# A change to a kernel

A Trainium2 kernel in Tile. Each change is traced through the code before it is run; then its result is given, and at the end why.

## The inputs

From the reference program:

~~~python
D_MODEL = 1024
BATCH = 1
SEQ = 1024
DEPTH = 2
N_MIXERS = 2
EXPAND = 2
D_INNER = EXPAND * D_MODEL
A_CHUNK = 128
A_GROUPS = 8
A_GROUP_DIM = D_INNER // A_GROUPS
B_HEADDIM = 64
B_HEADS = D_INNER // B_HEADDIM
B_GROUPS = 8
B_HEADS_PER_GROUP = B_HEADS // B_GROUPS
B_STATE = 128
B_CONV = 4
B_CHUNK = 128
B_GN = B_GROUPS * B_STATE
B_CONV_DIM = D_INNER + 2 * B_GN
B_IN_DIM = D_INNER + B_CONV_DIM + B_HEADS
N_A_LAYERS = (DEPTH + 1) // N_MIXERS
N_B_LAYERS = DEPTH // N_MIXERS
NORM_EPS = 1e-6
LN_EPS = 1e-5
kernel_name = "hybrid_sgu_ssd_interleaved"
_drawn_inputs = setup_inputs
def setup_inputs(seed: int = 0) -> dict:
    key = jax.random.key(seed)
    ks = jax.random.split(key, 20)
    f32 = jnp.float32
    nA, nB = N_A_LAYERS, N_B_LAYERS
    x = jax.random.normal(ks[0], (BATCH, SEQ, D_MODEL), f32)
    norm_w = 1.0 + 0.02 * jax.random.normal(ks[1], (DEPTH, D_MODEL), f32)
    final_norm_w = 1.0 + 0.02 * jax.random.normal(ks[2], (D_MODEL,), f32)
    a_w_in = jax.random.normal(ks[3], (nA, D_MODEL, 3 * D_INNER), f32) * D_MODEL ** -0.5
    a_ln_w = 1.0 + 0.02 * jax.random.normal(ks[4], (nA, D_INNER), f32)
    a_ln_b = 0.02 * jax.random.normal(ks[5], (nA, D_INNER), f32)
    a_w_s = jax.random.normal(ks[6], (nA, A_GROUPS, A_CHUNK, A_CHUNK), f32) * A_CHUNK ** -0.5
    a_b_s = 1.0 + 0.1 * jax.random.normal(ks[7], (nA, A_GROUPS, A_CHUNK), f32)
    a_w_out = jax.random.normal(ks[8], (nA, D_INNER, D_MODEL), f32) * D_INNER ** -0.5
    b_w_in = jax.random.normal(ks[9], (nB, D_MODEL, B_IN_DIM), f32) * D_MODEL ** -0.5
    b_conv_w = jax.random.normal(ks[10], (nB, B_CONV, B_CONV_DIM), f32) * B_CONV ** -0.5
    b_conv_b = 0.02 * jax.random.normal(ks[11], (nB, B_CONV_DIM), f32)
    dt0 = jnp.exp(jax.random.uniform(ks[12], (nB, B_HEADS), f32, np.log(1e-3), np.log(1e-1)))
    b_dt_bias = dt0 + jnp.log(-jnp.expm1(-dt0))
    b_a_log = jnp.log(jax.random.uniform(ks[13], (nB, B_HEADS), f32, 1.0, 16.0))
    b_d_skip = 1.0 + 0.1 * jax.random.normal(ks[14], (nB, B_HEADS), f32)
    b_norm_w = 1.0 + 0.02 * jax.random.normal(ks[15], (nB, D_INNER), f32)
    b_w_out = jax.random.normal(ks[16], (nB, D_INNER, D_MODEL), f32) * D_INNER ** -0.5
    return {"x": x, "norm_w": norm_w, "final_norm_w": final_norm_w,
            "a_w_in": a_w_in, "a_ln_w": a_ln_w, "a_ln_b": a_ln_b, "a_w_s": a_w_s, "a_b_s": a_b_s,
            "a_w_out": a_w_out,
            "b_w_in": b_w_in, "b_conv_w": b_conv_w, "b_conv_b": b_conv_b, "b_dt_bias": b_dt_bias,
            "b_a_log": b_a_log, "b_d_skip": b_d_skip, "b_norm_w": b_norm_w, "b_w_out": b_w_out}
def setup_inputs(seed=0):
    import zlib
    import numpy as np
    out = dict(_drawn_inputs(seed))
    spreads = {}
    factors = {'final_norm_w': 2.783,
     'a_ln_w': 7.191,
     'a_ln_b': 6.761,
     'b_conv_b': 3.19,
     'b_norm_w': 4.342}
    for name, (base, spread) in spreads.items():
        noise = np.random.default_rng([zlib.crc32(name.encode()), seed]).standard_normal(out[name].shape)
        drawn = base * np.exp(spread * noise) if base else spread * noise
        out[name] = __import__('jax').numpy.asarray(drawn.astype(out[name].dtype))
    for name, factor in factors.items():
        out[name] = (out[name] * factor).astype(out[name].dtype)
    return out
~~~

## The kernel

This version passes the check below. Parts that the changes do not touch are left out, as marked.

~~~python
from contextlib import ExitStack, nullcontext
import concourse.bass as bass
import concourse.tile as tile
from concourse import mybir
from concourse.masks import make_identity
from concourse._compat import with_exitstack
F32 = mybir.dt.float32
F32R = mybir.dt.float32r
AF = mybir.ActivationFunctionType
ALU = mybir.AluOpType
PSUM = bass.MemoryType.PSUM
DRAM = bass.MemoryType.DRAM
P = 128
T = 1024
D = 1024
DI = 2048
# ... lines 17 to 19 left out
G = 8
NH = 32
NORM_EPS = 1e-6
# ... lines 23 to 45 left out
):
# ... lines 47 to 50 left out
    b_w_in, b_w_out = b_w_in[0], b_w_out[0]
    cst = ctx.enter_context(tc.tile_pool(name="cst", bufs=1))
    sb = ctx.enter_context(tc.tile_pool(name="sb", bufs=1))
    psum = ExitStack()
    ctx.enter_context(psum)
    ps = [psum.enter_context(tc.tile_pool(name="ps", bufs=1, space=PSUM))]
    dr = ctx.enter_context(tc.tile_pool(name="dr", bufs=1, space=DRAM))
    def s8(shape, name, dt=F32):
        return sb.tile(shape, dt, name=name, tag="s8", bufs=16)
    def q4(shape, name):
        return sb.tile(shape, F32, name=name, tag="q4", bufs=6)
    def k2(shape, name, dt=F32):
        return sb.tile(shape, dt, name=name, tag="k2", bufs=4)
    def k1(shape, name):
        return sb.tile(shape, F32, name=name, tag="k1", bufs=3)
    def tiny(shape, name):
        return sb.tile(shape, F32, name=name, tag="tiny", bufs=8)
    def wr(shape, name="wr"):
        return sb.tile(shape, F32, name=name, tag="wr", bufs=4)
    def wh(shape):
        return sb.tile(shape, F32R, name="wh", tag="wh", bufs=3)
    def wl(shape):
        return sb.tile(shape, F32R, name="wl", tag="wl", bufs=3)
    def acc(name):
        return ps[0].tile([P, 512], F32, name=name, tag="acc", bufs=6)
    def acc2(name):
        return ps[0].tile([P, 2, 512], F32, name=name, tag="acc2", bufs=2)
    n_sm = [2]
    def sm(name):
        return ps[0].tile([P, 512], F32, name=name, tag="sm", bufs=n_sm[0])
# ... lines 81 to 83 left out
        ps[0] = psum.enter_context(tc.tile_pool(name=name, bufs=1, space=PSUM))
    def split(hi, lo, src, eng=None, sign=1.0):
# ... lines 86 to 89 left out
        return (eng or nc.vector).tensor_tensor(out=lo, in0=src, in1=hi.bitcast(F32), op=ALU.subtract)
    def load_raw(srcs, kt):
        raw = wr([P, kt, sum(s.shape[1] for s in srcs)])
        o = 0
        for s in srcs:
            w = s.shape[1]
            nc.sync.dma_start(out=raw[:, :, o:o + w], in_=s.rearrange("(k p) n -> p k n", p=P))
            o += w
        return raw
    def load_w(srcs, kt):
        raw = load_raw(srcs, kt)
        hi, lo = wh(raw.shape), wl(raw.shape)
        split(hi, lo, raw)
        return hi, lo
    def mm3(o, l, r, start, stop, more=False):
        kw = dict(skip_group_check=more)
        nc.tensor.matmul(out=o, lhsT=l[0], rhs=r[0], start=start, stop=False, **kw)
        nc.tensor.matmul(out=o, lhsT=l[0], rhs=r[1], start=False, stop=False, **kw)
        nc.tensor.matmul(out=o, lhsT=l[1], rhs=r[0], start=False, stop=stop, **kw)
    def rsqrt_a(v, n, rows=P):
        r = tiny([P, 8], "rr")[:rows, :n]
        nc.gpsimd.tensor_tensor(r, v, mhalf[:rows, :n], ALU.pow)
        return r
    def rsqrt_b(dst, v, r, n, rows=P):
        u = tiny([P, 8], "ru")[:rows, :n]
        if n == 1:
            nc.vector.scalar_tensor_tensor(u, r, v, r, ALU.mult, ALU.mult)
        else:
            nc.vector.tensor_tensor(u, r, r, ALU.mult)
            nc.vector.tensor_tensor(u, u, v, ALU.mult)
        nc.vector.tensor_scalar(u, u, -0.5, 1.5, ALU.mult, ALU.add)
        nc.vector.tensor_tensor(dst, r, u, ALU.mult)
    def rsqrt(dst, src, scale, eps, n, rows=P):
# ... lines 123 to 130 left out
    nc.gpsimd.affine_select(out=mask, in_=ones, pattern=[[1, P]], compare_op=ALU.is_ge,
                            fill=0.0, base=0, channel_multiplier=-1)
# ... lines 133 to 139 left out
    class Block:
        def __init__(self, H, W, token_major, done, eng=nc.vector, cols=256):
            self.H, self.W, self.token_major, self.done, self.eng = H, W, token_major, done, eng
            self.cols, self.units = cols, 2 if token_major else cols // P
            self.b, self.Y, self.acc, self.u, self.wide, self.t2 = {}, {}, {}, {}, False, None
            self.t4 = False
        def load(self, kh, j):
            self.b[kh, j] = load_raw(self.W(kh, j), 4)
        def add(self, dst, kh, j):
            o = 0
            for w in self.W(kh, j):
                n = w.shape[1]
                nc.gpsimd.dma_start(out=dst[:, :, o:o + n], in_=w.rearrange("(k p) n -> p k n", p=P),
                                    accum_op=ALU.add)
                o += n
        def sums_a(self):
            b12 = self.b[0, 1]
# ... lines 157 to 174 left out
        def sums(self):
            if self.t2 is None:
                b, TT = self.b, self.eng.tensor_tensor
                if self.wide:
                    t12 = s8([P, 2, 4, 256], "t12")
                    self.t1, self.t2 = t12[:, 0], t12[:, 1]
                else:
                    self.t1, self.t2 = q4([P, 4, self.cols], "t1"), q4([P, 4, self.cols], "t2")
                TT(out=self.t1, in0=b[0, 1], in1=b[0, 0], op=ALU.subtract)
                TT(out=self.t2, in0=b[1, 1], in1=self.t1, op=ALU.subtract)
        def prep(self, n, lo=None):
            b = self.b
            if self.eng is not None:
                self.sum_up(n)
            src = {1: b[0, 0], 2: b[1, 0], 4: b[1, 0], 7: b[0, 1], 3: b[1, 1]}.get(n)
            if src is None:
                src = self.t1 if n == 5 else self.t2
            h_, l_ = wh([P, 4, self.cols]), wl([P, 4, self.cols])
            split(h_, l_, src, lo)
            self.Y[n] = (h_, l_)
# ... lines 195 to 202 left out
        def mm(self, n, i, post=True, halves=(0, 1)):
# ... lines 204 to 226 left out
        def post(self, n, i, parts=(0, 1)):
# ... lines 228 to 242 left out
        def run(self, order=(1, 2, 6, 7, 4, 5, 3), behind={}, unit=None, lo=None):
# ... lines 244 to 257 left out
    def v_block(gp):
        def done(name, i, a, b):
# ... lines 260 to 267 left out
            t0 = th * 4 + 2 * i
# ... lines 269 to 271 left out
        def W(kh, j):
# ... lines 273 to 276 left out
    def head():
        blk = v_block(0)
        V, S, G = nc.vector, nc.scalar, nc.gpsimd
        TTv, TTg = V.tensor_tensor, G.tensor_tensor
        rows, F, TP, ss, rs = {}, {}, {}, {}, {}
# ... lines 282 to 314 left out
        def lo(name, t, src):
            h_, l_ = part(name, t)
# ... lines 317 to 319 left out
        def yhi(n, src, eng=S.copy):
            blk.Y[n] = (wh([P, 4, 256]), wl([P, 4, 256]))
            eng(out=blk.Y[n][0], in_=src)
        def ylo(n, src, eng=TTv):
            eng(out=blk.Y[n][1], in0=src, in1=blk.Y[n][0].bitcast(F32), op=ALU.subtract)
        def again(t):
            h_, l_ = part("A12", t)
# ... lines 327 to 333 left out
        def s4(t, eng=TTg):
            eng(out=F[t - 4][:, 1], in0=F[t - 4][:, 1], in1=F[t][:, 1], op=ALU.subtract)
        b = blk.b
        t1, t2 = q4([P, 4, 256], "t1"), q4([P, 4, 256], "t2")
        blk.t1, blk.t2 = t1, t2
# ... lines 339 to 345 left out
        for kh, j in ((0, 0), (1, 0), (0, 1), (1, 1)):
# ... lines 347 to 424 left out
        for kh, j in ((0, 0), (1, 0), (0, 1), (1, 1)):
# ... lines 426 to 454 left out
    bnw = lambda c, th: par[:, (160, 208)[th] + c:(161, 209)[th] + c]
    convb = lambda c: par[:, 176 + c:177 + c]
    for gp in range(G // 2):
# ... lines 458 to 461 left out
        if gp == 1:
            ws = q4([P, G, P], "ws")
            nc.sync.dma_start(out=ws, in_=a_w_s[0].rearrange("g t s -> t g s"))
            nc.gpsimd.affine_select(out=ws, in_=ws, pattern=[[0, G], [-1, P]], compare_op=ALU.is_ge,
                                    fill=0.0, base=0, channel_multiplier=1)
# ... lines 467 to 502 left out
    y_d, tail = [], []
    for g in range(G):
# ... lines 505 to 538 left out
        y_d.append(dr.tile([P, 2, T], F32, name=f"y_d{g}"))
        store = lambda: nc.gpsimd.dma_start(out=y_d[-1], in_=y)
        blk = Block(HS, lambda kh, j: [a_w_in[kh * 512:(kh + 1) * 512, j * DI + g * 256:j * DI + (g + 1) * 256]],
                    False, done_zu)
        if g < G - 1:
            blk.run(behind={6: normalize})
            for m in range(2):
                for th in range(2):
                    mix(m, th)
            store()
# ... lines 549 to 558 stand in the diff
            return self.u[{(0, 0): "u1", (0, 1): "u2", (1, 0): "c21", (1, 1): "u3"}[th, nb]]
        def row(self, th, tt, nb):
            return self.half(th, nb)[tt]
        def load_a(self, i, kh, c):
            if c % 2 == 0:
                self.A[i, kh, c // 2] = s8([P, 4, 512], "ya")
            raw = self.a(i, kh, c)
            g = 4 * kh + c
            src = self.src[g][:, :, i * 512:(i + 1) * 512]
# ... lines 568 to 574 stand in the diff
        def load_b(self, kh, nb, q):
            t = self.B[kh, nb, q] = s8([P, 4, 512], "wb")
            nc.sync.dma_start(out=t, in_=self.wv(kh, nb, q))
        def b12_plus(self, kh, q):
            t = self.B[0, 1, q]
            nc.scalar.mul(t, t, -1.0)
            nc.gpsimd.dma_start(out=t, in_=self.wv(kh, kh, q), accum_op=ALU.add)
        def a(self, i, kh, c):
            return self.A[i, kh, c // 2][:, 2 * (c % 2):2 * (c % 2) + 2, :]
        def b(self, kh, nb, c):
            return self.B[kh, nb, c // 2][:, 2 * (c % 2):2 * (c % 2) + 2, :]
        def prep(self, n, c):
            if (n, c) in self.ops:
                return
            self.fetch(n, c)
            A, B = self.a, self.b
# ... lines 591 to 611 stand in the diff
        def add(self, dst, src):
            nc.gpsimd.dma_start(out=dst, in_=src, accum_op=ALU.add)
        def sums(self, n, c):
            A, B = self.a, self.b
            if n == 2:
                self.add(A(0, 0, c), A(1, 1, c))
            elif n == 6:
# ... lines 619 to 643 stand in the diff
            if n == 4:
                t = s8([P, 4, 512], "u")
                self.u["c21"] = [t[:, k, :] for k in range(4)]
                for i in range(4):
# ... lines 648 to 658 stand in the diff
                    hook(n, c)
                X, Y = self.ops.pop((n, c))
                for i in range(4):
# ... lines 662 to 676 stand in the diff
            if c % 2 == 0:
                self.Y3.append((s8([P, 4, 512], "yh", F32R), s8([P, 4, 512], "yl", F32R)))
            s_ = slice(2 * (c % 2), 2 * (c % 2) + 2)
            split(self.Y3[-1][0][:, s_], self.Y3[-1][1][:, s_], self.b(1, 1, c))
        def prep_unit(self, i, eng=None):
            h_, l_ = wh([P, 8, P]), wl([P, 8, P])
            for q in range(2):
                s_ = slice(4 * q, 4 * q + 4)
                split(h_[:, s_], l_[:, s_], self.A[0, 1, q][:, :, i * P:(i + 1) * P], eng)
            self.ops[3, i] = h_, l_
        def last_mm(self, i):
            o = self.acc[3] = self.acc[5]
            Yh, Yl = zip(*self.Y3)
            if (3, i) not in self.ops:
                self.prep_unit(i)
            X = self.ops.pop((3, i))
# ... lines 693 to 695 left out
        def post(self, n, i):
# ... lines 697 to 711 left out
            if n in (2, 4, 5, 3):
                th, nb = {2: (0, 0), 4: (1, 0), 5: (1, 1), 3: (0, 1)}[n]
# ... lines 714 to 724 left out
        def square(self, th, tt, nb):
# ... lines 726 to 730 left out
            if nb == 0:
                nc.vector.tensor_scalar(ss[:, 0:1], ss[:, 0:1], 1.0 / D, NORM_EPS, ALU.mult, ALU.add)
        def rstd_half(self, th):
            v = stats[:, th * 4:th * 4 + 4, int(self.keep), :]
            nc.vector.scalar_tensor_tensor(v[:, :, 2], v[:, :, 1], 1.0 / D, v[:, :, 0], ALU.mult, ALU.add)
            r = tiny([P, 8], "rh")[:, 0:4]
            rsqrt_b(r, v[:, :, 2], rsqrt_a(v[:, :, 2], 4), 4)
            return r
        def rstd_a(self, th, tt):
            ss = self.ss[th, tt]
            nc.vector.scalar_tensor_tensor(ss[:, 2:3], ss[:, 1:2], 1.0 / D, ss[:, 0:1], ALU.mult, ALU.add)
            self.guess[th, tt] = rsqrt_a(ss[:, 2:3], 1)
        def rstd_b(self, th, tt):
            ss = self.ss.pop((th, tt))
            rsqrt_b(ss[:, 3:4], ss[:, 2:3], self.guess.pop((th, tt)), 1)
            return ss[:, 3:4]
# ... lines 747 to 753 stand in the diff
    f01_d = dr.tile([P, 4, 512], F32, name="f01_d")
    def store_h1(th, tt, nb):
        queue = nc.sync if nb else nc.scalar
        queue.dma_start(out=h1_d[th * 4 + tt][:, nb * 512:(nb + 1) * 512], in_=ao.row(th, tt, nb))
    def hook_a(n, c):
        if n == 1:
            ao.fetch(1, min(c + 2, 3))
        elif n == 7:
            ao.fetch(2, c), ao.fetch(22, c)
        elif n in (2, 6, 4):
            if n > 2:
                ao.fetch({6: 4, 4: 5}[n], c)
                store_h1(0, c, 0) if n == 6 else None
            ao.sums(n, c)
# ... lines 768 to 792 left out
    late = []
# ... lines 794 to 796 left out
    def z_block(b):
# ... lines 798 to 811 left out
        def W(kh, j):
# ... lines 813 to 815 left out
    def dt_load():
        raw = wr([P, 8, 32])
# ... lines 818 to 826 left out
        for kh in range(2):
# ... lines 828 to 841 left out
    SPILT, AHEAD = (0, 1, 3, 5), 16
    zb = [z_block(b) for b in range(4)]
    def into_b():
        V, S, Gp = nc.vector, nc.scalar, nc.gpsimd
        TTv, TTg = V.tensor_tensor, Gp.tensor_tensor
        blk = zb[0]
        nrm, F, TP, st = {}, {}, {}, {}
        def norm(th, tt, rs):
            row = nrm[th, tt] = q4([P, D], "nrm")
# ... lines 851 to 864 left out
        def lo(name, tt, src):
            h_, l_ = part(name, tt)
# ... lines 867 to 900 left out
        def rs(tt):
            return ao.rstd_b(0, tt)
        for n, _ in enumerate(ao.product(5, hook_a)):
# ... lines 904 to 907 left out
        for kh, j in ((0, 0), (1, 0), (0, 1), (1, 1)):
            blk.load(kh, j)
        ao.last_mm(0)
        for tt in (0, 1):
# ... lines 912 to 919 left out
        for tt in range(4):
# ... lines 921 to 954 left out
        blk.eng = V
        blk.fourth()
        blk.eng = None
# ... lines 958 to 961 left out
        for tt in range(4):
# ... lines 963 to 965 left out
        for tt in range(4):
# ... lines 967 to 977 left out
        for tt in range(4):
# ... lines 979 to 986 left out
        for kh, j in ((0, 0), (1, 0), (0, 1), (1, 1)):
            nxt.load(kh, j)
        for tt in range(4):
# ... lines 990 to 1006 left out
    V = nc.vector
    cs_d = dr.tile([8, NH, P], F32, name="cs_d")
    ecs_d = dr.tile([NH, T], F32, name="ecs_d")
    def decays():
# ... lines 1011 to 1053 left out
        last = dtw[:, 3, :]
# ... lines 1055 to 1057 left out
        for i, src in enumerate((dt, dte, cs, last)):
# ... lines 1059 to 1067 left out
        tok_of.update(tok=tok, decb=decb)
# ... lines 1069 to 1073 left out
    def conv_ops(dst, src, ch, halo=None):
# ... lines 1075 to 1083 left out
    def xbc_block(kind, gs):
        held, halos = {}, {}
# ... lines 1086 to 1089 left out
        def W(kh, j):
            return [b_w_in[kh * 512:(kh + 1) * 512, c:c + n] for c, n in cols(j)]
        def out(th, i, j, src, halo=None):
# ... lines 1093 to 1103 left out
        def done(name, i, a, u):
# ... lines 1105 to 1114 left out
            elif (i, j) in halos:
                todo.append(lambda: out(1, i, j, a, halos[i, j]))
            else:
                held[i, j] = a
        return Block(H2, W, False, done, None)
    def rest_a21():
        raw = s8([P, 4, 512], "f01")
        nc.sync.dma_start(out=raw, in_=f01_d)
        yield
        H2.update(new_H(("A21",)))
        split(*H2["A21"], raw)
    plain = [g for g in range(G) if g not in SPILT]
    sts = [{} for _ in range(G)]
    queue = []
    def drain(n=1):
        for _ in range(min(n, len(queue))):
# ... lines 1131 to 1147 stand in the diff
                split(*W[i, kh], raw.pop((i, kh)), nc.gpsimd if i else V)
                load(i + 1, kh)
# ... lines 1150 to 1155 stand in the diff
            if queue:
                queue[-1] += ops.pop(0)
            queue.extend(ops)
            if m == 1:
                queue.append([lambda: nc.scalar.activation(sts[g][kind], sts[g][kind], AF.Silu)])
            return len(queue) - n
        for kh in range(2):
            load(0, kh)
        yield
        for kh in range(2):
            prep(0, kh)
            yield
        last = 0
        for i, (g, kind) in enumerate(seq):
            for m in range(2):
                drain(len(queue) - last)
                ab = acc2("ab")
                for kh in range(2):
                    for th in (1, 0):
                        for k in range(4):
# ... lines 1176 to 1178 left out
                            if (kh, th, k) == (1, 0, 3):
                                last = push(g, kind, m, ab)
# ... lines 1181 to 1186 left out
    pj = projections()
    def blocks():
        ORDER, LAST = (1, 2, 6, 7, 5, 4, 3), (1, 2, 6, 5, 7, 3, 4)
# ... lines 1190 to 1194 left out
        seq = [(k, n) for k in range(len(bs)) for n in (ORDER if k < len(bs) - 1 else LAST)]
# ... lines 1196 to 1210 left out
        for at, (k, n) in enumerate(seq[1:], 1):
# ... lines 1212 to 1230 left out
            elif n == 6:
                next(pj)
            elif n == 5:
                next(a21)
            elif n == 4:
                next(pj)
# ... lines 1237 to 1239 left out
        next(a21, None)
    with tc.manual_schedule():
        into_b()
        blocks()
    next(pj)
    new_psum("ps_b")
# ... lines 1246 to 1264 stand in the diff
    def prefetch(g, th):
        st = sts[g]
        if g in xbc_d:
            t = st["xbc", th] = s8([P, 4, 512], "xbc")
            nc.sync.dma_start(out=t, in_=xbc_d[g][:, th])
        ze = st["ze", th] = s8([P, 4, 512], "ze")
        if g < G - 1:
            nc.sync.dma_start(out=ze[:, 0:2], in_=z_d[g][:, :, th * 512:(th + 1) * 512])
        for f in range(2):
            for pt in range(2):
                h = 4 * g + 2 * pt + f
                nc.sync.dma_start(out=ze[f * 64:(f + 1) * 64, 2 + pt],
                                  in_=ecs_d[h, th * 512:(th + 1) * 512].partition_broadcast(64))
    class Scan:
        def __init__(self, g, eng):
            self.g, self.st, self.eng = g, sts[g], eng
            self.wl, self.tp, self.cw, self.ps, self.state = {}, {}, {}, {}, {}
# ... lines 1282 to 1295 stand in the diff
            src = cs_d[c, 4 * self.g:4 * self.g + 4, :].rearrange("h l -> (h l)")
            nc.sync.dma_start(out=t.rearrange("p h l -> p (h l)"), in_=src.partition_broadcast(P))
        def pe_a(self, c):
            tp = self.tp[c] = sm("tp")
            for i, m in enumerate((0, 1, 2)):
                nc.tensor.transpose(out=tp[:, i * P:(i + 1) * P], in_=self.x(m, c), identity=ident)
            nc.tensor.matmul(out=tp[:, 384:512], lhsT=self.x(2, c), rhs=self.x(3, c), start=True, stop=True)
        def decay(self, c):
            wl = self.wl[c]
            for j in range(4):
                nc.scalar.activation(wl[:, j, :], wl[:, j, :], AF.Relu, scale=-1.0,
                                     bias=tokc(2, c, self.g)[:, j:j + 1])
            nc.scalar.activation(wl, wl, AF.Exp, scale=-1.0)
        def tokens(self, c):
            g, tp = self.g, self.tp.pop(c)
# ... lines 1311 to 1319 left out
        def weights(self, c):
            wl = self.wl[c]
            V.tensor_tensor(out=wl, in0=wl, in1=self.cw[c][:, 640:768].unsqueeze(1).broadcast_to([P, 4, P]),
                            op=ALU.mult)
        def pe_b(self, c, ends=None):
            w, wl = self.cw[c], self.wl.pop(c)
            yy = sm("yy")
# ... lines 1327 to 1340 left out
            if ends is not None:
                ends.sum_b(sp[:, 256:512])
            self.ps[c] = yy, sp
        def carry(self, c):
            if 0 < c < 7:
                s_ = self.state[c] = k1([P, 256], "state")
                db = tok_of["decb"][:, c * NH + 4 * self.g:c * NH + 4 * self.g + 4]
                self.eng.tensor_tensor(out=s_.rearrange("p (h d) -> p h d", h=4),
                                       in0=self.state[c - 1].rearrange("p (h d) -> p h d", h=4),
                                       in1=db.unsqueeze(2).broadcast_to([P, 4, 64]), op=ALU.mult)
        def update(self, c):
            if c == 0:
                self.state[0] = k1([P, 256], "state")
# ... lines 1354 to 1361 stand in the diff
                                in1=self.st["ze", c // 4][:, 2:4, c % 4 * P:c % 4 * P + P], op=ALU.mult)
            for pt in range(2):
                V.scalar_tensor_tensor(t2[:, pt, :], self.x(pt, c), dsk[:, 2 * self.g + pt:2 * self.g + pt + 1],
                                       yy[:, pt * P:(pt + 1) * P], ALU.mult, ALU.add)
# ... lines 1366 to 1373 stand in the diff
            if self.g < G - 1:
                nc.sync.dma_start(out=gd[self.g][:, :, th * 512:(th + 1) * 512], in_=self.z(4 * th, 4))
        def sum_a(self):
            nc.gpsimd.tensor_tensor(out=self.sq[:, 0, :], in0=self.sq[:, 0, :], in1=self.sq[:, 1, :], op=ALU.add)
        def sum_b(self, pr=None):
            pr = sm("pr") if pr is None else pr
            n = 1 if self.g < G - 1 else 2
# ... lines 1381 to 1386 left out
                nc.scalar.copy(out=self.sr[h * 64:h * 64 + 1], in_=pr[h * 64:h * 64 + 1, 0:256])
        def sum_c(self, th):
            nc.sync.dma_start(out=ss_d[self.g, th * 512:(th + 1) * 512].rearrange("(h t) -> h t", h=2),
                              in_=self.sr[0:65:64])
    def group_rstd(g, t0, n):
# ... lines 1392 to 1442 stand in the diff
                if g not in scan:
                    scan[g] = Scan(g, nc.gpsimd)
                getattr(scan[g], f)(c, *a)
        prefetch(0, 0)
        project(AHEAD // 2 + 1)
        while todo or late:
            convolve()
        for n in range(2):
            at("load", n)
        drain(1)
        for n in range(2):
            at("decay", n)
        drain(len(queue))
        at("pe_a", 0), at("tokens", 0), at("weights", 0)
        drain(len(queue))
        project(AHEAD)
# ... lines 1459 to 1468 stand in the diff
            if n > 0:
                at("weights", n + 1)
            at("decay", n + 2)
            at("carry", n + 1)
            at("tokens", n + 2)
            at("gate", n)
# ... lines 1475 to 1481 stand in the diff
                elif c % 4 == 1:
                    sc.sum_a()
                elif c % 4 == 3:
                    sc.sum_c(th)
            if g > 0:
                if c == 4:
                    rs[g] = group_rstd(g - 1, 0, T)
# ... lines 1489 to 1607 stand in the diff
        for tt in range(4):
            bo.last_mm(tt)
            if 0 < tt < 3:
                bo.prep_unit(tt + 1)
            if tt:
                bo.post(3, tt - 1)
                bo.rstd_a(0, tt - 1)
            finish_b(1, tt, r1[:, tt:tt + 1])
            if tt:
                finish_b(0, tt - 1, bo.rstd_b(0, tt - 1))
# ... lines 1618 to 1626 stand in the diff
_OUTS = [((1, 1024, 1024), 'float32')]
def kernel(**inputs):
    import numpy as _np
    import concourse.bacc as _bacc
    import concourse.tile as _tile
    from concourse import mybir as _mybir
    from concourse.bass_utils import run_bass_kernel_spmd as _run
    nc = _bacc.Bacc("TRN2", target_bir_lowering=False, num_devices=1)
    arrays, args = {}, []
    for name in _INS:
        a = _np.ascontiguousarray(inputs[name])
        arrays[f"in_{name}_dram"] = a
        args.append(nc.dram_tensor(f"in_{name}_dram", a.shape, _mybir.dt.from_np(a.dtype), kind="ExternalInput").ap())
    for i, (shape, dtype) in enumerate(_OUTS):
        dt = _mybir.dt.from_np(_np.dtype(dtype))
        args.append(nc.dram_tensor(f"out_{i}_dram", shape, dt, kind="ExternalOutput").ap())
# ... lines 1643 to 1645 left out
    got = tuple(r.results[0][f"out_{i}_dram"] for i in range(len(_OUTS)))
    return got[0]
~~~

## The check

Each version is built for the chip and then run in the instruction-level simulator with its race detector on. The run must end, and the outputs must be finite and agree with the reference within bounds. A version can fail by a data race, a semaphore race, a deadlock, NaN or inf, wrong values, a read of memory that it has not written, or a refusal by the build. The simulator fills memory that was never written with NaN and refuses most reads of bytes that still belong to an earlier tile. Tile gives a tile its slot at its first write; tiles of one tag take their slots in the order in which the code first writes them, while other ready work may be reordered; a deadlock over slots is found when the kernel is built.

## Change 1, to the kernel above

~~~diff
--- before.py
+++ after.py
@@ -549,10 +549,9 @@
         else:
             blk.run((1, 2, 6, 7, 4, 5), {6: normalize})
     class Out:
-        ORDER = (1, 7, 2, 6, 4, 5, 3)
-        def __init__(self, src, w, scale, res, accs, keep, ran):
+        def __init__(self, src, w, scale, res, accs, keep, order):
             self.src, self.w, self.scale, self.res, self.accs, self.keep = src, w, scale, res, accs, keep
-            self.ran, self.had, self.late = ran, set(), []
+            self.order, self.had, self.late, self.raw = order, set(), [], {}
             self.A, self.B, self.ops, self.acc, self.u, self.ss, self.guess = {}, {}, {}, {}, {}, {}, {}
             self.Y3 = []
         def half(self, th, nb):
@@ -568,7 +567,10 @@
             if self.scale is None:
                 nc.sync.dma_start(out=raw, in_=src)
             else:
-                self.scale(raw, src, g, i)
+                self.raw[i, kh, c] = self.scale(raw, src, g, i)
+        def ready(self, i, kh, c):
+            if (i, kh, c) in self.raw:
+                self.raw.pop((i, kh, c))()
         def wv(self, kh, nb, q):
             r = kh * 1024 + q * 512
             return self.w[r:r + 512, nb * 512:(nb + 1) * 512].rearrange("(k p) n -> p k n", p=P)
@@ -591,21 +593,17 @@
             (i, j), (k, l) = {1: ((0, 0), (0, 0)), 7: ((0, 0), (0, 1)), 2: ((0, 1), (1, 0)),
                               6: ((0, 0), (0, 0)), 4: ((1, 1), (1, 0)), 5: ((1, 0), (0, 1))}[n]
             x, y = A(i, j, c), B(k, l, c)
+            self.ready(i, j, c)
             xh, xl = (sb.tile([P, 2, 512], F32R, name=m, tag="wr", bufs=4) for m in ("xh", "xl"))
             yh, yl = wh([P, 2, 512]), wl([P, 2, 512])
             split(xh, xl, x, sign=-1.0 if n == 6 else 1.0)
             split(yh, yl, y)
             self.ops[n, c] = (xh, xl), (yh, yl)
-            if n == 1:
-                self.add(x, self.src[c][:, :, 512:1024] if self.scale is None else A(1, 0, c))
-                if self.scale is None:
-                    if c % 2:
-                        self.b12_plus(1, c // 2)
-                elif c == 2:
-                    self.b12_plus(1, 0)
+            if n == 1 and self.scale is None:
+                self.add(x, self.src[c][:, :, 512:1024])
+                if c % 2:
+                    self.b12_plus(1, c // 2)
             elif n == 7:
-                if c == 0 and self.scale is not None:
-                    self.b12_plus(1, 1)
                 self.add(B(0, 0, c), y)
             elif n == 2:
                 nc.scalar.mul(y, y, -1.0)
@@ -619,25 +617,19 @@
                 self.add(B(1, 0, c), B(0, 0, c))
                 self.add(A(0, 1, c), A(0, 0, c))
             elif n == 4:
-                if self.scale is not None:
-                    if c % 2 == 0:
-                        self.b12_plus(0, c // 2)
-                    self.add(A(1, 0, c), A(1, 1, c))
-                else:
-                    if c == 1:
-                        self.b12_plus(0, 1)
-                    nc.vector.tensor_tensor(out=A(1, 0, c), in0=A(1, 0, c), in1=A(1, 1, c), op=ALU.add)
+                if c == 1:
+                    self.b12_plus(0, 1)
+                nc.vector.tensor_tensor(out=A(1, 0, c), in0=A(1, 0, c), in1=A(1, 1, c), op=ALU.add)
         def fetch(self, n, c):
-            need = {1: (("a", 0, 0), ("b", 0, 0), ("b", 0, 1)), 11: (("a", 0, 0), ("b", 0, 0)),
-                    2: (("a", 0, 1), ("b", 1, 0)), 22: (("a", 1, 1),), 4: (("b12", 0, 1),),
-                    5: (("b", 1, 1),)}.get(n, ())
-            if n in ((4,) if self.scale is None else (1, 11)):
-                need += ("a", 1, 0),
+            need = {1: (("a", 0, 0), ("b", 0, 0), ("b", 0, 1)), 2: (("a", 0, 1), ("b", 1, 0)), 22: (("a", 1, 1),),
+                    4: (("b12", 0, 1), ("a", 1, 0)), 5: (("b", 1, 1),)}.get(n, ())
             for kind, i, k in need:
-                at = kind, i, k, c if kind == "a" else c // 2
-                if at not in self.had:
-                    self.had.add(at)
-                    (self.load_a if kind == "a" else self.load_b)(*at[1:])
+                self.get(kind, i, k, c)
+        def get(self, kind, i, k, c):
+            at = kind, i, k, c if kind == "a" else c // 2
+            if at not in self.had:
+                self.had.add(at)
+                (self.load_a if kind == "a" else self.load_b)(*at[1:])
         def product(self, n, hook=None):
             if n in (1, 2, 5):
                 self.acc[n] = self.accs(n)
@@ -648,11 +640,12 @@
                     nc.sync.dma_start(out=t[:, i, :], in_=self.res(4 + i, 0))
             o = self.acc[n] = self.acc[{7: 1, 6: 1, 4: 1, 3: 5}.get(n, n)]
             more = n not in (1, 2, 5)
-            seq = [(m, c) for m in self.ORDER[:6] for c in range(4)]
+            seq = [(m, c) for m in self.order[:6] for c in range(4)]
+            now = n != 2 or self.order[1] == 7
             for c in range(4):
                 self.prep(n, c)
                 at = seq.index((n, c)) + 1
-                if at < len(seq) and seq[at][0] in self.ran:
+                if at < len(seq):
                     self.prep(*seq[at])
                 self.flush()
                 if hook is not None:
@@ -662,15 +655,15 @@
                     for k in range(2):
                         mm3(o[i], [m[:, k, i * P:(i + 1) * P] for m in X], [m[:, k, :] for m in Y],
                             not more and c == 0 and k == 0, c == 3 and k == 1, more)
-                    if c == 3 and i:
+                    if c == 3 and i and now:
                         self.post(n, i - 1)
-                    if c == 3 and i == 3:
+                    if c == 3 and i == 3 and now:
                         self.post(n, i)
-                    if n == 2 and i == 0:
+                    if n == (2 if self.order[1] == 7 else 6) and i == 0:
                         self.add(self.row(0, c, 0), self.res(c, 0))
                     if n == 4 and i == 3:
                         self.add(self.row(1, c, 1), self.res(4 + c, 1))
-                    if n == (4 if self.scale is not None else 5) and i == 3:
+                    if n == 5 and i == 3:
                         self.add(self.row(0, c, 1), self.res(c, 1))
                     yield
         def prep_last(self, c):
@@ -747,7 +740,7 @@
     h1_d = [dr.tile([P, D], F32, name=f"h1_d{t}") for t in range(NT)]
     ao = Out(y_d, a_w_out, None, lambda t, nb: xr[t][:, nb * 512:(nb + 1) * 512],
              lambda n: [f("ao") for f in {1: (acc, acc, acc, acc), 2: (acc, acc, sm, sm), 5: (sm, sm, acc, acc)}[n]],
-             True, Out.ORDER)
+             True, (1, 7, 2, 6, 4, 5, 3))
     H2 = {}
     nwb = q4([P, D], "nwb")
     nc.sync.dma_start(out=nwb, in_=norm_w[1, :].partition_broadcast(P))
@@ -1131,17 +1124,17 @@
             for f in queue.pop(0):
                 f()
     def projections():
-        seq = [(g, kind) for g in plain for kind in ("x", "bc")]
+        seq = [(g, kind) for g in plain for kind in ("x", "bc")] + [(G - 1, "z")]
         raw, W = {}, {}
         def cols(g, kind):
-            return ((DI + g * 256, DI + g * 256 + P) if kind == "x"
+            return ((g * 256, g * 256 + P) if kind == "z" else (DI + g * 256, DI + g * 256 + P) if kind == "x"
                     else (2 * DI + g * P, 2 * DI + 1024 + g * P))
         def load(i, kh):
             if i < len(seq):
                 c = cols(*seq[i])
                 r = slice(kh * 512, (kh + 1) * 512)
-                raw[i, kh] = load_raw([b_w_in[r, c[0]:c[0] + 256]] if seq[i][1] == "x" else
-                                      [b_w_in[r, k:k + P] for k in c], 4)
+                raw[i, kh] = load_raw([b_w_in[r, k:k + P] for k in c] if seq[i][1] == "bc" else
+                                      [b_w_in[r, c[0]:c[0] + 256]], 4)
         def prep(i, kh):
             if i < len(seq):
                 W[i, kh] = wh([P, 4, 256]), wl([P, 4, 256])
@@ -1150,6 +1143,10 @@
         def push(g, kind, m, a):
             if m == 0:
                 sts[g][kind] = s8([P, 2, T], kind)
+            if kind == "z":
+                queue.append([lambda: nc.scalar.activation(sts[g][kind][:, m, :], a.rearrange("p a b -> p (a b)"),
+                                                           AF.Silu)])
+                return 1
             ops = conv_ops(sts[g][kind][:, m, :], a.rearrange("p a b -> p (a b)"), (cols(g, kind)[m] - DI) // P)
             n = len(queue)
             ops = [[o] for o in ops]
@@ -1246,19 +1243,6 @@
     def tokc(v, c, g):
         q, j = c // 2, c % 2
         return tok_of["tok"][:, v, j, q * 32 + 4 * g:q * 32 + 4 * g + 4]
-    def z_last(Z):
-        c = (G - 1) * 256
-        W = [load_w([b_w_in[kh * 512:(kh + 1) * 512, c:c + 256]], 4) for kh in range(2)]
-        for th in range(2):
-            az = acc2("az")
-            for kh in range(2):
-                for m in range(2):
-                    for k in range(4):
-                        mm3(az[:, m, :], [w[:, k, m * P:(m + 1) * P] for w in W[kh]],
-                            [h_[:, k, :] for h_ in H2[f"A{2 - th}{kh + 1}"]], kh == 0 and k == 0, kh == 1 and k == 3)
-                    if (kh, m) == (1, 1):
-                        nc.scalar.activation(Z[:, :, th * 512:(th + 1) * 512], az, AF.Silu)
-                    yield
     gd = []
     ss_d = dr.tile([G, T], F32, name="ss_d")
     rs_d = dr.tile([G, T], F32, name="rs_d")
@@ -1282,14 +1266,14 @@
             if g < G - 1:
                 gd.append(dr.tile([P, 2, T], F32, name=f"g_d{g}"))
             else:
-                gd.append(self.st["Z"])
+                gd.append(self.st["x"])
         def x(self, m, c):
             if self.g in xbc_d:
                 return self.st["xbc", c // 4][:, m, c % 4 * P:c % 4 * P + P]
             return self.st["x" if m < 2 else "bc"][:, m % 2, c * P:(c + 1) * P]
         def z(self, c, n=1):
             if self.g == G - 1:
-                return self.st["Z"][:, :, c * P:(c + n) * P]
+                return self.st["x"][:, :, c * P:(c + n) * P]
             return self.st["ze", c // 4][:, 0:2, c % 4 * P:(c % 4 + n) * P]
         def load(self, c):
             t = self.wl[c] = k2([P, 4, P], "wl")
@@ -1354,8 +1338,12 @@
                 V.tensor_copy(out=self.state[0], in_=self.ps[0][1][:, 0:256])
             elif c < 7:
                 V.tensor_tensor(out=self.state[c], in0=self.ps[c][1][:, 0:256], in1=self.state[c], op=ALU.add)
+        def y(self, c):
+            if self.g == G - 1:
+                return self.z(c)
+            return self.cw[c][:, 768:1024].rearrange("p (m l) -> p m l", m=2)
         def out(self, c):
-            yy, t2 = self.ps.pop(c)[0], self.cw[c][:, 768:1024].rearrange("p (m l) -> p m l", m=2)
+            yy, t2 = self.ps.pop(c)[0], self.y(c)
             if c > 0:
                 t1 = k1([P, 2, P], "t1")
                 V.tensor_tensor(out=t1, in0=yy[:, 256:512].rearrange("p (m l) -> p m l", m=2),
@@ -1366,8 +1354,12 @@
             if c > 0:
                 self.eng.tensor_tensor(out=t2, in0=t2, in1=t1, op=ALU.add)
         def gate(self, c):
-            t2 = self.cw.pop(c)[:, 768:1024].rearrange("p (m l) -> p m l", m=2)
-            return self.eng.tensor_tensor(out=self.z(c), in0=self.z(c), in1=t2, op=ALU.mult)
+            if self.g < G - 1:
+                self.eng.tensor_tensor(out=self.z(c), in0=self.z(c), in1=self.y(c), op=ALU.mult)
+            self.cw.pop(c)
+        def gate_half(self, th):
+            y = self.z(4 * th, 4)
+            V.tensor_tensor(out=y, in0=y, in1=self.st["z"][:, :, th * 512:(th + 1) * 512], op=ALU.mult)
         def squares(self, th):
             sq = self.sq = q4([P, 2, 512], "gsq")
             nc.scalar.activation(sq, self.z(4 * th, 4), AF.Square)
@@ -1392,51 +1384,130 @@
         c = n // P
         sv = tiny([P, 8], "sv")[:, 0:c]
         nc.sync.dma_start(out=sv, in_=ss_d[g, t0:t0 + n].rearrange("(p c) -> p c", c=c))
-        behind = lambda i: nullcontext() if i is None else tc.issue_after(i.ins)
         got = []
-        def guess(after=None):
-            with behind(after):
-                nc.vector.tensor_scalar(sv, sv, 1.0 / 256, NORM_EPS, ALU.mult, ALU.add)
-                got.append(rsqrt_a(sv, c))
-        def tail(after=None, queue=nc.gpsimd):
+        def guess():
+            nc.vector.tensor_scalar(sv, sv, 1.0 / 256, NORM_EPS, ALU.mult, ALU.add)
+            got.append(rsqrt_a(sv, c))
+        def tail():
             rv = tiny([P, 8], "rvv")[:, 0:c]
-            with behind(after):
-                rsqrt_b(rv, sv, got[0], c)
-            queue.dma_start(out=rs_d[g, t0:t0 + n].rearrange("(p c) -> p c", c=c), in_=rv)
+            rsqrt_b(rv, sv, got[0], c)
+            nc.sync.dma_start(out=rs_d[g, t0:t0 + n].rearrange("(p c) -> p c", c=c), in_=rv)
         return guess, tail
-    def last_steps():
-        sc = Scan(G - 1, V)
-        def a(c):
-            sc.load(c), sc.pe_a(c), sc.decay(c), sc.tokens(c), sc.weights(c)
-        a(0)
-        yield
-        for c in range(8):
-            if c < 7:
-                a(c + 1)
-                yield
-            sc.pe_b(c), sc.carry(c), sc.update(c), sc.out(c)
-            last = sc.gate(c)
-            if c == 1:
-                prefetch(G - 1, 1)
-                rs = group_rstd(G - 2, 0, T)
-            if c in (2, 3):
-                rs[c - 2](last)
-            if c % 4 == 3:
-                sc.squares(c // 4), sc.sum_b(), sc.sum_c(c // 4)
+    rbs = {}
+    def weights(g, th):
+        if (g, th) not in rbs:
+            n = min(2 - g % 2, G - 1 - g) or 1
+            t = q4([P, 2, 512], "rb")
+            nc.sync.dma_start(out=t[:, 0:n], in_=rs_d[g:g + n, th * 512:(th + 1) * 512].partition_broadcast(P))
+            for k in range(n):
+                rbs[g + k, th] = t[:, k]
+        return rbs[g, th]
+    def gscale(raw, src, g, th):
+        rb = weights(g, th)
+        if g < G - 1:
+            nc.sync.dma_start(out=raw, in_=src)
+            src = raw
+        def scale():
+            for m in range(2):
+                V.scalar_tensor_tensor(raw[:, m, :], src[:, m, :], bnw(2 * g + m, th), rb, ALU.mult, ALU.mult)
+        return scale
+    outr = out.rearrange("(c p) d -> c p d", p=P)
+    def accs_b(n):
+        if n == 1:
+            return [t[:, i, :] for t in [acc2("bo") for _ in range(2)] for i in range(2)]
+        return [sm("bo") for _ in range(4)]
+    bo = Out(gd, b_w_out, gscale, lambda t, nb: h1_d[t][:, nb * 512:(nb + 1) * 512], accs_b, False,
+             (1, 2, 7, 6, 4, 5, 3))
+    end = {}
+    def hook_b(n, c):
+        last, get = end["scan"], bo.get
+        at = n, c
+        if at == (1, 0):
+            for k in (2, 3):
+                get("a", 0, 0, k)
+            get("b", 0, 0, 2)
+            for k in (0, 1):
+                get("a", 0, 1, k)
+            get("b", 1, 0, 0), get("a", 0, 1, 2), get("b", 1, 0, 2)
+        elif at == (1, 1):
+            last.sum_b(), last.sum_c(0), last.squares(1)
+        elif at == (1, 2):
+            last.sum_b(), last.sum_c(1)
+            end["half"] = [group_rstd(G - 1, 0, 512)]
+            for k in (0, 1):
+                get("a", 1, 0, k)
+            get("b", 0, 1, 0)
+        elif at == (1, 3):
+            end["half"][0][0]()
+            end["half"].append(group_rstd(G - 1, 512, 512))
+        elif n == 2:
+            if c < 2:
+                end["half"][c][1]()
+            if c == 0:
+                end["half"][1][0]()
+                for k in (2, 3):
+                    get("a", 1, 0, k)
+                get("b", 0, 1, 2)
+            elif c == 1:
+                get("a", 0, 1, 3)
+            elif c == 2:
+                get("a", 1, 1, 0), get("a", 1, 1, 1)
+            if c % 2 == 0:
+                bo.b12_plus(1, c // 2)
+            bo.ready(1, 0, c)
+            bo.add(bo.a(0, 0, c), bo.a(1, 0, c))
+        elif n == 7:
+            if c == 0:
+                get("a", 1, 1, 2), get("a", 1, 1, 3)
+            bo.ready(1, 1, c)
+            bo.sums(2, c)
+        elif n == 6:
+            bo.sums(6, c)
+            if c % 2 == 0:
+                get("b12", 0, 1, c)
+            if c == 0:
+                end["fnwb"] = q4([P, D], "fnwb")
+                nc.sync.dma_start(out=end["fnwb"], in_=final_norm_w.partition_broadcast(P))
+            elif c == 3:
+                bo.b12_plus(0, 0)
+        elif n == 4:
+            bo.sums(4, c)
+            bo.post(2, c)
+            if c % 2:
+                get("b", 1, 1, c - 1)
+        elif n == 5:
+            bo.prep_last(c)
+            if c < 2:
+                weigh_left(c)
             if c == 3:
-                half = group_rstd(G - 1, 0, 512)
-            if c in (4, 5):
-                half[c - 4](last)
-            yield
+                bo.prep_unit(0)
+    def finish_b(th, tt, rs):
+        l, r = bo.row(th, tt, 0), bo.row(th, tt, 1)
+        nc.scalar.activation(l, l, AF.Identity, scale=rs)
+        nc.sync.dma_start(out=outr[th * 4 + tt][:, 0:512], in_=l)
+        nc.vector.scalar_tensor_tensor(r, r, rs, end["fnwb"][:, 512:], ALU.mult, ALU.mult)
+        nc.sync.dma_start(out=outr[th * 4 + tt][:, 512:], in_=r)
+    def weigh_left(th):
+        for tt in range(4):
+            r = bo.row(th, tt, 0)
+            nc.vector.tensor_tensor(out=r, in0=r, in1=end["fnwb"][:, 0:512], op=ALU.mult)
     def scans():
-        chunks = [(g, c) for g in range(G - 1) for c in range(8)]
-        N = len(chunks)
+        chunks = [(g, c) for g in range(G) for c in range(8)]
+        N, M = len(chunks), 50
         scan, rs, ran = {}, {}, [0]
         total = 32 * len(plain)
+        def fill():
+            yield from pj
+            yield from bo.product(1, hook_b)
+        fl = fill()
         def project(upto):
             while ran[0] < upto:
-                next(pj, None)
+                next(fl, None)
                 ran[0] += 1
+        def want(at):
+            if at < M:
+                return AHEAD + (total - AHEAD) * at // M
+            return total + 20 * (at - M) // (N - M)
         def at(f, n, *a):
             if 0 <= n < N:
                 g, c = chunks[n]
@@ -1459,10 +1530,18 @@
         at("pe_a", 1), at("tokens", 1), at("weights", 1)
         at("load", 2)
         for n, (g, c) in enumerate(chunks):
-            want = lambda f: AHEAD + (total - AHEAD) * (n + f) // N
+            if n == M + 3:
+                drain(len(queue))
+            elif n == N - 5:
+                end["scan"] = scan[G - 1]
+                for k in range(2):
+                    bo.get("a", 0, 0, k)
+                bo.get("b", 0, 0, 0)
+            elif n == N - 2:
+                bo.prep(1, 0)
             p = g if c >= 4 else g - 1
-            at("pe_b", n, scan[p] if c % 4 == 3 and p >= 0 else None)
-            project(want(.5))
+            at("pe_b", n, scan[p] if c % 4 == 3 and 0 <= p < G - 1 else None)
+            project(want(n + .5))
             at("pe_a", n + 2)
             at("update", n)
             at("out", n)
@@ -1475,7 +1554,7 @@
             drain()
             at("load", n + 3)
             th = 0 if c >= 4 else 1
-            if p >= 0:
+            if 0 <= p < G - 1:
                 sc = scan[p]
                 if c % 4 == 0:
                     sc.squares(th)
@@ -1489,119 +1568,20 @@
                 elif c == 6:
                     rs[g][0]()
                 elif c == 7:
-                    rs[g][1](None, nc.sync)
+                    rs[g][1]()
             if c == 0:
                 prefetch(g, 1)
-            if c == 4:
+            if c == 4 and g < G - 1:
                 prefetch(g + 1, 0)
-            project(want(1))
-        project(total)
-        sc = scan[G - 2]
+            project(want(n + 1))
         drain(len(queue))
-        sc.squares(1), sc.sum_a(), sc.sum_b(), sc.sum_c(1)
-    def interleave(a, na, b, nb):
-        ia = 0
-        for i in range(nb):
-            next(b, None)
-            while ia * nb < (i + 1) * na:
-                next(a, None)
-                ia += 1
-        for _ in b:
+        sc = scan[G - 1]
+        sc.gate_half(0), sc.gate_half(1), sc.squares(0)
+        for _ in fl:
             pass
-        for _ in a:
-            pass
-    with tc.manual_schedule():
-        scans()
-    rbs = {}
-    def weights(g, th):
-        if (g, th) not in rbs:
-            n = min(2 - g % 2, G - 1 - g) or 1
-            t = q4([P, 2, 512], "rb")
-            nc.sync.dma_start(out=t[:, 0:n], in_=rs_d[g:g + n, th * 512:(th + 1) * 512].partition_broadcast(P))
-            for k in range(n):
-                rbs[g + k, th] = t[:, k]
-        return rbs[g, th]
-    def gscale(raw, src, g, th):
-        rb = weights(g, th)
-        if g < G - 1:
-            nc.sync.dma_start(out=raw, in_=src)
-            src = raw
-        for m in range(2):
-            V.scalar_tensor_tensor(raw[:, m, :], src[:, m, :], bnw(2 * g + m, th), rb, ALU.mult, ALU.mult)
-    outr = out.rearrange("(c p) d -> c p d", p=P)
-    def accs_b(n):
-        if n == 1:
-            return [t[:, i, :] for t in [acc2("bo") for _ in range(2)] for i in range(2)]
-        return [sm("bo") for _ in range(4)]
-    bo = Out(gd, b_w_out, gscale, lambda t, nb: h1_d[t][:, nb * 512:(nb + 1) * 512], accs_b, False, (1, 7, 2))
-    def finish_b(th, tt, rs):
-        l, r = bo.row(th, tt, 0), bo.row(th, tt, 1)
-        nc.scalar.activation(l, l, AF.Identity, scale=rs)
-        nc.sync.dma_start(out=outr[th * 4 + tt][:, 0:512], in_=l)
-        nc.vector.scalar_tensor_tensor(r, r, rs, fnwb[:, 512:], ALU.mult, ALU.mult)
-        nc.sync.dma_start(out=outr[th * 4 + tt][:, 512:], in_=r)
-    def weigh_left(th):
-        for tt in range(4):
-            r = bo.row(th, tt, 0)
-            last = nc.vector.tensor_tensor(out=r, in0=r, in1=fnwb[:, 0:512], op=ALU.mult)
-        return last
-    def bo_first():
-        yield from bo.product(1)
-        for n, _ in enumerate(bo.product(7)):
-            if n in (4, 8, 12):
-                bo.fetch(2, n // 4 - 1)
-            yield
-    NZ = 3
-    prev = sts[G - 1]
-    prev["Z"] = s8([P, 2, T], "Z")
-    zl = z_last(prev["Z"])
-    last_ssd = last_steps()
-    for _ in range(NZ):
-        next(zl)
-    for c in range(2):
-        bo.fetch(11, c)
-    for _ in range(8 - NZ):
-        next(last_ssd)
-        next(zl)
-    for _ in zl:
-        pass
-    interleave(last_ssd, 9 + NZ, bo_first(), 32)
     def into_end():
-        rs7 = []
-        def hook(n, c):
-            if (n, c) == (2, 0):
-                bo.fetch(2, 2)
-                rs7.extend(group_rstd(G - 1, 512, 512))
-                rs7[0]()
-                bo.fetch(22, 0)
-            elif (n, c) == (2, 1):
-                bo.fetch(2, 3)
-                rs7[1](None, nc.scalar)
-                bo.fetch(22, 1)
-                bo.sums(2, 0)
-            elif (n, c) == (2, 2):
-                bo.fetch(22, 2)
-                bo.sums(2, 1)
-            elif (n, c) == (2, 3):
-                bo.fetch(22, 3)
-                bo.sums(2, 2)
-            elif n in (6, 4):
-                if (n, c) == (6, 0):
-                    bo.sums(2, 3)
-                if c % 2:
-                    bo.fetch({6: 4, 4: 5}[n], c - 1)
-                bo.sums(n, c)
-                if (n, c) == (6, 2):
-                    weigh_left(0)
-            elif n == 5:
-                bo.prep_last(c)
-                if c == 1:
-                    weigh_left(1)
-                if c == 3:
-                    bo.prep_unit(0)
-        bo.ran = Out.ORDER
-        for n in (2, 6, 4, 5):
-            for _ in bo.product(n, hook):
+        for n in (2, 7, 6, 4, 5):
+            for _ in bo.product(n, hook_b):
                 pass
         bo.prep_unit(1)
         r1 = bo.rstd_half(1)
@@ -1618,9 +1598,8 @@
         bo.post(3, 3)
         bo.rstd_a(0, 3)
         finish_b(0, 3, bo.rstd_b(0, 3))
-    fnwb = q4([P, D], "fnwb")
-    nc.sync.dma_start(out=fnwb, in_=final_norm_w.partition_broadcast(P))
     with tc.manual_schedule():
+        scans()
         into_end()
 _INS = ['x', 'norm_w', 'final_norm_w', 'a_w_in', 'a_ln_w', 'a_ln_b', 'a_w_s', 'a_b_s', 'a_w_out', 'b_w_in',
         'b_conv_w', 'b_conv_b', 'b_dt_bias', 'b_a_log', 'b_d_skip', 'b_norm_w', 'b_w_out']
~~~

### Trace

1. The diff, hunk by hunk.
 - `Out`: `ORDER`/`ran` become `order`. `scale` now returns a closure kept in `self.raw`, and `ready` runs it.
 - `prep`: calls `ready`; the `bo` in-prep sums move to hooks.
 - `sums(4)`, `fetch`, `get`: one path for both products; code 11 goes.
 - `product`: `post(2)` is deferred for `bo`, and residual adds move to products 6 and 5.
 - `ao`: the order becomes a literal.
 - `projections`: `(G - 1, "z")` is a ninth entry, filling an `s8` tile `z`. `z_last` goes.
 - `Scan`: group 7 keeps y in `st["x"]`; `gate_half` multiplies by z.
 - `group_rstd`: `issue_after` goes, and the stores go to `nc.sync`.
 - `last_steps`, `interleave`, `bo_first` go. `hook_b` and `fill` come; `scans` covers 64 chunks.
 - `fnwb` moves into `hook_b` (tag `q4`). `scans` and `into_end` share one manual schedule.

2. `ao`: `order[1]` is 7, so `now` is always true. The residual add into `row(0, c, 0)` stays in product 2. The add for `row(0, c, 1)` was at n == 5 when `scale` was None, as now. With `scale` None nothing enters `self.raw`, so `ready` does nothing. `ao` is unchanged.

3. Deferred `post(2)` in `bo`: do its banks survive until read? Product 2 takes four `sm` tiles; `bo.post(2, c)` runs in product 4's hook for c = 0..3; product 5 takes the next four `sm` tiles afterwards. `weigh_left(0)` and `weigh_left(1)` run at (5, 0) and (5, 1), after `post(2)` and `post(4)`. The body of `post` is left out, but these printed orders agree with it being called once per tile.

4. The z projection: does its second PSUM tile get read before `bo` takes the `acc2` slots? `plain` is [2, 4, 6, 7], so `total` is 128. M = 50, N = 64, and `want(at)` is 128 + 20*(at-50)//14 from 50 on. The loop body's yields are left out, so bound them. Before the change the eight entries had to be finished by `project(total)`, as no later line advanced `pj`. The last push is in the last loop iteration, so an entry costs at most about 16 steps. The ninth ends by about step 144. `want(61.5)` is 128 + 230//14 = 144, and `drain()` follows in that iteration, emitting the queued Silu. The next steps come after it, so the `acc2` slots are free.

5. When, then, does `fl` enter `bo.product(1, hook_b)`? `want(62)` is 128 + 240//14 = 145. Thus `project(want(n + 1))` at n = 61 resumes past the end of `pj` and runs product 1 to its first yield: `prep(1, 0)`, `prep(1, 1)`, `flush`, `hook_b(1, 0)`, then the first matmuls. Were the entry a step or two later, `want(63)` = 146 and `want(63.5)` = 147 would still reach it by the early part of n = 63. `end["scan"]` was set at n = 59 (`N - 5`), so the hook finds its name.

6. What does `hook_b(1, 0)` read? `get("a", 0, 1, 2)` calls `load_a(0, 1, 2)`, so g = 4*1 + 2 = 6, and `self.scale` calls `weights(6, 0)` at once; only the multiply is delayed. Earlier `weights(4, 0)` covers 4 and 5 (`min(2, 3)` = 2), so (6, 0) is absent. It issues `nc.sync.dma_start(out=t[:, 0:n], in_=rs_d[g:g + n, ...])` with n = `min(2, 1)` = 1: row 6, columns 0 to 511.

7. Who writes row 6 of `rs_d`? Only the `tail` of `group_rstd(6, 0, T)`. In `scans` that is g = 7: built at c == 4 (n = 60), `rs[g][0]()` at c == 6 (n = 62), `rs[g][1]()` at c == 7 (n = 63). The tail follows `project(want(63.5))` in n = 63. The read is therefore emitted at n = 61, two chunks ahead of its writer. Tile orders accesses by how the code traces them, so it makes the later write wait for the read, not the reverse. Nothing else writes that row.

8. Could the late `ready` save it? `scale()` runs in `prep(2, 2)`, but it reads `rb`, already filled from the unwritten row. The DMA is not repeated, since `rbs[6, 0]` and `had` are set. Group 6's data is safe: `gd[6]` for th = 0 is stored by `squares(0)` near n = 52.

9. A side effect agrees with the early start: at n = 62, `bo.prep(1, 0)` finds `(1, 0)` already popped and splits again. The raw closure is gone, so no second scaling occurs; it costs `wr`, `wh`, `wl` slots whose only users are the splits. Harmless by itself.

10. Slots, briefly. `s8` at product start: x, bc, z, one `ze`, and A00, B00, B01 first halves make 7; the hook adds six, 13 of 16. Later gets come after `ze`, `bc` and z are finished. `q4`: four `rb` and two `gsq` fill six; the seventh, at (1, 2), follows the scaling in `prep(1, 1)` that ends the first `rb`. No cycle shows.

11. Group 7's own rows: guesses and tails for `group_rstd(G - 1, ...)` run at (1, 3), (2, 0) and (2, 1), and `get("a", 0, 1, 3)` comes after the first tail. That is ordered in time.

12. Weighing. The read of `rs_d[6, 0:512]` precedes its only write in program order on every schedule, provided the left-out yields fit step 4's bound. It fetches bytes never written, NaN in the simulator. The unwritten read is the first event. Forecast: a read of memory not yet written; NaN is its consequence.

Verdict before the run: it reads memory that it has not written, or goes out of bounds (chance of passing: 14 in 100).

### Result

The version deadlocked.

~~~text
DeadlockException: Deadlock detected!
Tile xh_11801 (needed by I-11805, InstTensorCopy from kernel.py::89) is waiting for a slot of tag 'wr' of pool 'sb' (bufs=4); all of that tag's slots are held by xh_11757, xh_11767, xl_11758, xl_11768.
If the tiles on a line above must be live at the same time, raise bufs= for their tag or give some of them another tag.
  line 1622, in kernel: with _tile.TileContext(nc) as tc:
~~~

## Trying a fix

`xh_11801` asks for a `wr` slot while two pairs, `xh_11757`/`xl_11758` and `xh_11767`/`xl_11768`, fill all four. They are the operands of `prep(1, 0)` and `prep(1, 1)`: `want(62)` = 128 + 20*12//14 = 145 enters product 1 at the end of n = 61, and it yields with most matmuls of c = 0 untraced. At n = 62 `bo.prep(1, 0)` finds that entry popped and splits again, before the matmuls that would free a pair. Step 9 wrongly calls this harmless. The change's factor 20 set it off. The nine projection entries take 9*16 = 144 steps, so the loop must stop there. A factor of 16 does that, and also moves `hook_b(1, 0)`, which reads row 6 of `rs_d`, behind the tail at n = 63; moving only the prep would leave that read early.

~~~diff
--- before.py
+++ after.py
@@ -1508,5 +1508,5 @@
             if at < M:
                 return AHEAD + (total - AHEAD) * at // M
-            return total + 20 * (at - M) // (N - M)
+            return total + 16 * (at - M) // (N - M)
         def at(f, n, *a):
             if 0 <= n < N:
~~~

`want(64)` becomes 144, so product 1 starts after the loop, the final drain and `gate_half`. The single early `prep(1, 0)` keeps one `wr` pair and likely the third `wh` and `wl` slot beside the two z weight tiles. Row 6 is then written before it is read. The risk is that the last push lies beyond step 144, which rests on left-out yields, or that the later hooks hide a slot cycle; the counts of `s8` and `q4` still fit. Chance of passing: 80 in 100.

The patched version passed the check.

The pass confirms that stopping the loop at step 144 clears the cycle; that nine entries of 16 steps end there rests on left-out yields. Not run on a chip, the patch cures the fault and gives up overlapping product 1's first four steps with the last chunks. "so the loop must stop there" is false: an earlier `bo.prep(1, 0)`, before n = 62, with the row 6 fetch moved to `at == (1, 1)`, could mend it too.

## Why change 1 failed

A tile's slot comes free only when its last users finish, and those of at least one holder must not stand behind the request that waits for a slot of the tag. Steps 147 and 148, the i = 2 and 3 matmuls, follow `pe_b(63)`, which likely needs `weights(63)`, on Vector behind the blocked split's subtract. Before the change `bo.product(1)` made its own preparations, after `scans`. Second rule: a DMA that reads DRAM bytes which the kernel itself writes must be traced after that write.

On a chip. The build stops while the instructions are being ordered, so no program exists and nothing reaches a chip.

The trace in hindsight. Step 9 found the fatal call and closed it wrongly: "it costs `wr`, `wh`, `wl` slots whose only users are the splits. Harmless by itself." The words on the users are true of the repeated split's tiles, which no matmul reads; "Harmless by itself" is false. All four `wr` slots were held by the tiles of the product's own `prep(1, 0)` and `prep(1, 1)`, which its matmuls had still to read, and step 9 never counted them. Step 10's "No cycle shows" left out `wr`.

Steps 4 and 5 hold: product 1 starts at the end of n = 61. Steps 6 to 8 also hold, as a second fault that no run reached. In the patched version `hook_b(1, 0)` runs after the loop, and so after the tail of n = 63. Step 12 was wrong to call that read "the first event" and to forecast it as the failure, because the build stopped earlier.

To carry over. When a change calls a preparation ahead of a generator that also makes it and pops it, work out which runs first. If the early call comes late, count the tag's slots held and where their last readers stand in the issue order.
